# A change to a kernel

A Trainium2 kernel in raw Bass. Each change is traced through the code before it is run; then its result is given, and at the end why.

## The inputs

From the reference program:

~~~python
D_MODEL = 1024
BATCH = 1
SEQ = 1024
DEPTH = 1
MIX_DIM = D_MODEL
RWKV_HEADS = 8
RWKV_HEAD_DIM = 64
RWKV_DIM = RWKV_HEADS * RWKV_HEAD_DIM
LORA_W = 64
LORA_A = 64
LORA_G = 128
DIFF_HEADS = 4
DIFF_HEAD_DIM = 64
DIFF_DIM = DIFF_HEADS * 2 * DIFF_HEAD_DIM
RWKV_COLS = 3 * RWKV_DIM + LORA_W + LORA_A + LORA_G
DIFF_COLS = 3 * DIFF_DIM
IN_COLS = RWKV_COLS + DIFF_COLS
Q_BLOCK = 128
D_FF = 2816
CONV_WIDTH = 3
DECAY_SCALE = math.exp(-0.5)
RWKV_LN_EPS = 64e-5
NORM_EPS = 1e-6
SUBLN_EPS = 1e-5
NEG_INF = -1e30
CHUNK = 64
HEAD_DIM = 64
H_FOX = 8
H_CHK = 8
W_FOX = H_FOX * HEAD_DIM
W_CHK = H_CHK * HEAD_DIM
LEFT_CHUNKS = 8
MAX_REL = 128
N_REL = 2 * MAX_REL + 1
N_BRANCH = 2
D_FF_2 = 4 * D_MODEL
EPS = 1e-6
NEG = -1e30
N_IN = 3 * W_FOX + H_FOX + 3 * W_CHK + N_BRANCH * D_MODEL
SPLITS = tuple(np.cumsum([W_FOX, W_FOX, W_FOX, H_FOX, W_CHK, W_CHK, W_CHK]).tolist())
_drawn_inputs = setup_inputs
def setup_inputs(seed=0):
    out = dict(first_inputs(seed))
    for name, value in second_inputs(seed + 1).items():
        if name != "x":
            out[name + "_2"] = value
    return out
def setup_inputs(seed=0):
    import zlib
    import numpy as np
    out = dict(_drawn_inputs(seed))
    spreads = {}
    factors = {'k_k': 8.0,
     'ln_x_b': 5.452,
     'lambda_q1': 8.0,
     'conv_b': 3.24,
     'norm1_2': 8.0,
     'rel_bias_2': 3.632,
     'norm2_2': 4.076,
     'final_norm_2': 2.673}
    for name, (base, spread) in spreads.items():
        noise = np.random.default_rng([zlib.crc32(name.encode()), seed]).standard_normal(out[name].shape)
        drawn = base * np.exp(spread * noise) if base else spread * noise
        out[name] = __import__('jax').numpy.asarray(drawn.astype(out[name].dtype))
    for name, factor in factors.items():
        out[name] = (out[name] * factor).astype(out[name].dtype)
    return out
~~~

## The kernel

This version passes the check below. Parts that the changes do not touch are left out, as marked.

~~~python
import math
from contextlib import ExitStack
import numpy as np
import concourse.bass as bass
from concourse import mybir
F32 = mybir.dt.float32
F32R = mybir.dt.float32r
ALU = mybir.AluOpType
ACT = mybir.ActivationFunctionType
AX_X = mybir.AxisListType.X
P = 128
T = 1024
D = 1024
KT = D // P
TT = T // P
HALF = 512
# ... lines 17 to 21 left out
FF_TILES = D_FF // P
FF2_TILES = 4096 // P
IN_TILES = 26
# ... lines 25 to 61 left out
DOWN1 = FF_TILES // 2
# ... lines 63 to 66 left out
        self.sem, self.names, self.at = sem, names, 0
# ... lines 68 to 71 left out
    def done(self, instruction, name):
        assert self.names[self.at % len(self.names)] == name, (name, self.names[self.at % len(self.names)])
        self.at += 1
        instruction.then_inc(self.sem, 1)
    def wait(self, eng, name, j):
        eng.wait_ge(self.sem, j * len(self.names) + (len(self.names) + self.index[name] + 1))
# ... lines 78 to 82 left out
def build_program(nc, a, out):
    ctx = ExitStack()
    with ctx:
        base = 16512
        KB = 1024
        def at(name, offset_kb, shape, dt=F32):
            return nc.alloc_sbuf_tensor_at(name, shape, dt, offset=base + int(offset_kb * KB))
# ... lines 90 to 93 left out
        xh = at("xh", 0, [P, KT, T], F32R)
        xl = at("xl", 32, [P, KT, T], F32R)
# ... lines 96 to 101 left out
        spread_odd = at("spread_odd", 207, [P, P])
        ones = at("ones", 207.5, [P, 32])
        headones = at("headones", 206.25, [P, P])
# ... lines 105 to 110 stand in the diff
        y = at("y", 112, [P, KT, T])
        xin = at("xin", 112, [P, TT, D])
        shifted = at("shifted", 148, [P, T + 8])
# ... lines 114 to 125 left out
        dh_last = at("dh_last", 0, [P, 2, D], F32R)
        dl_last = at("dl_last", 8, [P, 2, D], F32R)
# ... lines 128 to 144 left out
        def bank2(slot):
            return ps[:, 2 * slot:2 * slot + 2, :]
        residual = dram("residual", (KT, P, T))
# ... lines 148 to 208 left out
        osb1 = [at("osb1_0", 156.25, [P, TT, P]), at("osb1_1", 200, [P, TT, P])]
        pbuf1 = at("pbuf1", 161.25, [P, 3, 2, T])
        ost1 = at("ost1", 128, [P, 2, HALF], F32R)
        ost1_lo = at("ost1_lo", 140, [P, 2, HALF], F32R)
        sq_out = at("sq_out", 102, [P, P])
# ... lines 214 to 220 stand in the diff
        ls = at("ls", 128, [P, 2, T], F32R)
        qs2 = at("qs2", 88, [P, 2, T], F32R)
# ... lines 223 to 244 left out
        src_ready = sem("src_ready")
        src_stored = [sem(f"src_stored{s}") for s in range(2)]
        x_hi = sem("x_hi")
        x_sq = sem("x_sq")
        x_lo = sem("x_lo")
# ... lines 250 to 259 left out
        evac_done = sem("evac_done")
# ... lines 261 to 265 left out
        def col(name, i, n=1):
            return cols[:, COL[name] + i:COL[name] + i + n]
# ... lines 268 to 284 left out
        def unit_products(pe, n, s, ready=None, first=False, x=None, before=None):
            hi, lo = x or (xh, xl)
            pe.wait_ge(w_lo, n + 1)
            if not first:
                pe.wait_ge(evac_done, n - 1)
            for kt in range(KT):
                if before is not None:
                    before(kt)
                if ready is not None:
                    pe.wait_ge(x_lo, ready + kt + 1)
# ... lines 295 to 303 left out
        def square_act(act, q, tile):
            if q >= 2:
                act.wait_ge(ss_done, q - 1)
            nc.scalar.activation(sq[:, q % 2, :], tile, ACT.Square).then_inc(x_sq, 1)
# ... lines 308 to 315 left out
        def square_sum_pe(pe, q):
            if q and q % KT == 0:
                pe.wait_ge(stat_root, q // KT)
            pe.wait_ge(x_sq, q + 1)
            quarter_sums(sq[:, q % 2, :], q % KT == 0, q % KT == KT - 1).then_inc(ss_done, 1)
        def post_sums_pe(pe, q):
# ... lines 322 to 324 left out
            pe.wait_ge(x_sq, q + KT)
            quarter_sums(sq[:, 1, :], False, True).then_inc(ss_done, 1)
        spread = bank2(3)
        def spread_pe(pe, k):
            pe.wait_ge(rstd_ready, k + 1)
            for w, half in ((spread_even, 0), (spread_odd, 1)):
                for r in range(2):
                    mm = nc.tensor.matmul(ps[:, 6 + r, half * T // 4:(half + 1) * T // 4], w[ROWS[r], :], root[ROWS[r], :],
# ... lines 333 to 337 left out
        def square_sum_dve(dve, q):
            dve.wait_ge(x_sq, q + 1)
            if q % KT == 0:
                if q:
                    dve.wait_ge(stat_root, q // KT)
                nc.vector.tensor_copy(ss[:, :], sq[:, q % 2, :]).then_inc(ss_done, 1)
            else:
# ... lines 345 to 358 stand in the diff
                square_sum_dve(dve, q)
        def apart(eng):
            eng.sem_inc(marks, 1)
        def stat_root_act(act, k):
            act.wait_ge(ss_done, KT * (k + 1))
            nc.scalar.activation(root[:, :], ps[:, STAT_BANK, 0:T // 4], ACT.Sqrt, bias=small[:, 0:1], scale=1.0 / D)\
                .then_inc(stat_root, 1)
        def stat_reciprocal(dve, k):
            dve.wait_ge(stat_root, k + 1)
            nc.vector.reciprocal(root[:, :], root[:, :]).then_inc(rstd_ready, 1)
        def paced_units(pe, n, s, r0, q0, k):
            def products(u, kt):
                t = (s + u) % 2
                return three_products(2 * t, wh[:, t, kt, :], wl[:, t, kt, :], xh[:, kt, :], xl[:, kt, :],
                                      kt == 0, kt == KT - 1)
            for kt in range(KT):
                square_sum_pe(pe, q0 + kt)
                if kt == 0:
                    pe.wait_ge(w_lo, n + 1)
                    pe.wait_ge(evac_done, n - 1)
                pe.wait_ge(x_lo, r0 + kt + 1)
                mm = products(0, kt)
                if kt == 3:
                    pe.wait_ge(w_lo, n + 2)
                    pe.wait_ge(evac_done, n)
# ... lines 384 to 431 left out
        out_act = Steps(sem("out_act"), ["square", "root", "ln0", "ln1", "hi"])
        out_dve = Steps(sem("out_dve"), ["sum", "mean", "center", "var", "rr", "norm", "gate0", "gate1"])
        out_pool = Steps(sem("out_pool"), ["lo"])
# ... lines 435 to 443 left out
        def prepare_pe(pe, j, what):
            mm = nc.tensor.matmul
            if what == "lora0" or what == "lora1":
# ... lines 447 to 457 left out
                elif h == 1:
# ... lines 459 to 467 left out
        def scores_of_block(pe, j, b):
            if b == 0:
# ... lines 470 to 477 stand in the diff
                    t = slice(b * P + r * CHUNK, b * P + (r + 1) * CHUNK)
                    ins = tile64(ps[ROWS[r], 4 * hh + 2 * g, i * P:(i + 1) * P], bt[ROWS[hh], t],
# ... lines 480 to 784 left out
        def ln_act(act, j):
            for h in range(2):
                out_pe.wait(act, f"tY{h}", j)
                out_act.done(fn_act(y_mix[:, h * HALF:(h + 1) * HALF], ps[:, out_bank(j) + 4 * h, :], ACT.Identity,
                                    bias=col("ln_x_b", j), scale=col("ln_x_w", j)), f"ln{h}")
# ... lines 790 to 849 left out
        def prepare_dve(dve, j, what):
            tt, stt = nc.vector.tensor_tensor, nc.vector.scalar_tensor_tensor
            done = pre_dve.done
            k = rkv_of(j, 1)
            if what == "sum":
                pre_act.wait(dve, "w1", j)
                pre_act.wait(dve, "Pi", j - 1)
                pre_sum.done(nc.vector.tensor_tensor_scan(css[:, :], chunk_mask[:, :], sg[:, :], 0.0, ALU.mult, ALU.add), "css")
                pre_sum.wait(dve, "css", j)
                pre_sum.done(tt(sg[:, :], css[:, :], sg[:, :], ALU.subtract), "cp")
            elif what == "clamp":
                pre_root.wait(dve, "r1", j)
                done(nc.vector.tensor_scalar(kb[:, :], kb[:, :], 1e-12, None, ALU.max), "clamp")
                pre_dve.wait(dve, "clamp", j)
            elif what[:2] == "rc":
                part = kb[:, int(what[2]) * (T // 4):(int(what[2]) + 1) * (T // 4)]
                done(nc.vector.reciprocal(part, part), what)
            elif what == "keys":
                pre_dve.wait(dve, "rc3", j)
                pre_norm.wait(dve, "n1", j)
                done(stt(out=kk[:, :], in0=k, scalar=col("k_k", j), in1=kb[:, :], op0=ALU.mult, op1=ALU.mult), "kk")
                pre_dve.wait(dve, "kk", j)
                pre_act.wait(dve, "a1", j)
                done(tt(kb[:, :], kk[:, :], iclr[:, :], ALU.mult), "kb")
            elif what == "mixed":
                pre_dve.wait(dve, "kb", j)
                done(nc.vector.tensor_scalar(iclr[:, :], iclr[:, :], 1.0, col("k_a", j), ALU.subtract, ALU.mult), "ka")
                pre_dve.wait(dve, "ka", j)
                done(stt(out=k, in0=iclr[:, :], scalar=1.0, in1=k, op0=ALU.add, op1=ALU.mult), "km")
            elif what == "decayed":
                pre_act.wait(dve, "Pp", j)
                rw_pe.wait(dve, "SK1", j - 1)
                rw_dve.wait(dve, "G1", j - 1)
                done(stt(out=ar[:, :, 0, :], in0=blocks(kk[:, :]), scalar=-1.0, in1=blocks(sg[:, :]), op0=ALU.mult,
                         op1=ALU.mult), "A")
                done(tt(ar[:, :, 1, :], blocks(rkv_of(j, 0)), blocks(dec[:, :]), ALU.mult), "R")
                pre_pool.wait(dve, "Kh", j - 1)
                done(tt(bt[:, :], kb[:, :], dec_inv[:, :], ALU.mult), "Bt")
            else:
                pre_dve.wait(dve, "km", j)
                done(tt(ktl[:, :], k, dec_inv[:, :], ALU.mult), "Kt")
                rw_pool.wait(dve, "pcI", j - 1)
                done(nc.vector.tensor_copy(pc[:, 0:T // CHUNK], dec[:, CHUNK - 1:T:CHUNK]), "pc")
        def scores_dve(dve, j):
            tt = nc.vector.tensor_tensor
# ... lines 895 to 928 left out
        def gate_dve(dve, j):
            for h in range(2):
                out_pe.wait(dve, f"gate{h}", j)
                out_act.wait(dve, f"ln{h}", j)
                part = slice(h * HALF, (h + 1) * HALF)
                out_dve.done(nc.vector.tensor_tensor(y_mix[:, part], ps[:, out_bank(j) + 4 * h, :], y_mix[:, part], ALU.mult),
                             f"gate{h}")
        def center_dve(dve, j):
            tt = nc.vector.tensor_tensor
# ... lines 938 to 957 left out
        def rwkv_dve(dve, j):
            tt = nc.vector.tensor_tensor
# ... lines 960 to 1013 left out
        def key_ends_pool(pool, j):
            tt = nc.gpsimd.tensor_tensor
# ... lines 1016 to 1021 left out
        def prepare_pool(pool, j):
            tt = nc.gpsimd.tensor_tensor
# ... lines 1024 to 1033 left out
        def rwkv_pool(pool, j):
            tt = nc.gpsimd.tensor_tensor
# ... lines 1036 to 1084 left out
        def d1_names():
            pe, act, dve = ["tv00", "s00", "tv01", "s01"], ["vt00", "vt01", "ex000", "ex001"], ["sl0", "mx000", "mx001"]
            for b in range(HEADS1 + 1):
                if b < HEADS1:
                    act.append(f"sc{b}0")
                    dve += [f"rl{b}0", f"w{b}0"]
                if b:
                    dve.append(f"os{b - 1}7")
# ... lines 1093 to 1099 stand in the diff
                dve += [f"mx{b}1{m}" for m in range(2)] + [f"pb{b}0"]
                for n in range(TT):
                    more = n + 2 < TT
                    if more:
# ... lines 1104 to 1110 stand in the diff
                        dve += [f"mx{b}{n + 2}{m}" for m in range(2)]
                    pe += [f"t{b}{n}{g}" for g in groups1(n)]
                    act.append(f"pt{b}{n}0")
# ... lines 1114 to 1119 left out
                        dve.append(f"os{b}{n - 1}")
                    if n in (2, 3) and b:
                        dve.append(f"lo{b - 1}{n - 2}")
# ... lines 1123 to 1128 stand in the diff
                        act.append(f"sq{b}{n - 1}")
                    if n == TT - 1 and b + 1 < HEADS1:
                        pe += [f"tv{b + 1}0", f"s{b + 1}0", f"tv{b + 1}1"]
# ... lines 1132 to 1137 left out
        d1_pe, d1_act, d1_dve = (Steps(sem(name), names)
                                 for name, names in zip(("d1_pe", "d1_act", "d1_dve"), d1_names()))
# ... lines 1140 to 1152 left out
        def stage1_free(eng, u):
            if u == 0:
                eng.wait_ge(src_stored[1], 16 * 4)
# ... lines 1156 to 1159 left out
        def d1_program_pe(pe):
# ... lines 1161 to 1163 left out
            def fill(count):
                for _ in range(count):
# ... lines 1166 to 1168 left out
                    kt, part, h = k // 6, k % 6 // 2, k % 2
                    if k == 0:
                        pe.wait_ge(w_lo, n + 1)
                        pe.wait_ge(evac_done, n if u < 12 else n - 1)
# ... lines 1173 to 1179 left out
            def bank_free(use):
                for steps, name in turned[0]:
                    steps.wait(pe, name, 0)
                turned[0] = use
            def scores(b, n):
                if n == 0:
                    pe.wait_ge(d1_loaded, 160 * (b + 1))
                if n:
                    d1_dve.wait(pe, f"mx{b}{n - 1}1", 0)
                elif b:
                    d1_dve.wait(pe, f"mx{b - 1}{TT - 1}1", 0)
# ... lines 1191 to 1200 left out
            def turn_values(b, h):
                bank_free([(d1_act, f"vt{b}{h}")])
# ... lines 1203 to 1206 left out
            def turn(b, n, g):
                d1_dve.wait(pe, f"pb{b}{n}", 0)
                bank_free([(d1_dve if g else d1_act, f"pt{b}{n}{g}")])
                for k in range(4 * g, min(4 * g + 4, n + 1)):
                    ins = nc.tensor.transpose(ps[:, 4, (k - 4 * g) * P:(k - 4 * g + 1) * P],
# ... lines 1212 to 1218 stand in the diff
                d1_pe.done(ins, f"to{b}{h}")
            def output(b, n):
                d1_act.wait(pe, f"pt{b}{n}0", 0)
                if n >= 4:
                    d1_dve.wait(pe, f"pt{b}{n}1", 0)
                d1_act.wait(pe, f"vt{b}1", 0)
                if n:
                    d1_dve.wait(pe, f"os{b}{n - 1}", 0)
                elif b:
                    d1_dve.wait(pe, f"os{b - 1}{TT - 1}", 0)
# ... lines 1229 to 1235 left out
            pe.wait_ge(evac_done, FIRST1)
# ... lines 1237 to 1265 left out
            d1_dve.wait(pe, f"os{b}{TT - 1}", 0)
# ... lines 1267 to 1273 left out
        def d1_program_act(act):
            fn = nc.scalar.activation
            def values(b):
                for h in range(2):
# ... lines 1278 to 1280 left out
                    d1_act.done(fn(vt1[b % 2][:, 4 * h:4 * h + 4, :], ps[:, 4, :], ACT.Copy), f"vt{b}{h}")
            def exps(b, n):
                size = (n + 1) * P
                for m in range(2):
                    d1_dve.wait(act, f"mx{b}{n}{m}", 0)
                    part = pbuf1[:, (TT * b + n) % 3, m, 0:size]
                    d1_act.done(fn(part, part, ACT.Exp, scale=-1.0, bias=negmax1[:, n, m:m + 1],
                                   accum_out=rowsum1[:, n, m:m + 1]), f"ex{b}{n}{m}")
            def scale(b, n):
                part = pbuf1[:, (TT * b + n) % 3, 0, 0:(n + 1) * P]
                d1_dve.wait(act, f"rl{b}{n}", 0)
                d1_act.done(fn(part, part, ACT.Copy, scale=rowsum1[:, n, 0:1]), f"sc{b}{n}")
            def square(b, n):
# ... lines 1294 to 1303 stand in the diff
                d1_act.done(fn(ost1[:, h, :], ps[:, 4, :], ACT.Copy, scale=small[:, 4:5]), f"ot{b}{h}")
            def store(b):
                d1_act.wait(act, f"ot{b}1", 0)
                act.dma_start(parked1[b, 0], ost1[:, :, :].bitcast(F32).rearrange("p h n -> p (h n)"))\
                    .then_inc(parked1_stored, 16)
                d1_dve.wait(act, f"lo{b}1", 0)
# ... lines 1310 to 1313 left out
            for b in range(HEADS1):
                scale(b, 0)
# ... lines 1316 to 1360 left out
        def d1_program_dve(dve):
            tt, stt = nc.vector.tensor_tensor, nc.vector.scalar_tensor_tensor
            shifts = []
            def slope(b):
                if b:
                    d1_dve.wait(dve, f"mx{b - 1}{TT - 1}1", 0)
# ... lines 1367 to 1369 left out
            def maxima(b, n):
# ... lines 1371 to 1373 left out
                if step >= 3:
                    ob, on = divmod(step - 3, TT)
                    d1_pe.wait(dve, f"t{ob}{on}{on // 4}", 0)
                d1_dve.wait(dve, f"sl{b}", 0)
# ... lines 1378 to 1382 left out
            def inverse(b, n):
                d1_act.wait(dve, f"ex{b}{n}1", 0)
                d1_dve.done(nc.vector.reciprocal(rowsum1[:, n, :], rowsum1[:, n, :]), f"rl{b}{n}")
                d1_dve.wait(dve, f"rl{b}{n}", 0)
                d1_dve.done(tt(weight1[:, n:n + 1], rowsum1[:, n, 1:2], small[:, 2:3], ALU.mult), f"w{b}{n}")
            def combine(b, n):
                d1_act.wait(dve, f"sc{b}{n}", 0)
                d1_dve.wait(dve, f"w{b}{n}", 0)
                p = pbuf1[:, (TT * b + n) % 3, :, 0:(n + 1) * P]
                d1_dve.done(stt(out=p[:, 0, :], in0=p[:, 1, :], scalar=weight1[:, n:n + 1], in1=p[:, 0, :],
                                op0=ALU.mult, op1=ALU.add), f"pb{b}{n}")
            def output(b, n):
                d1_pe.wait(dve, f"o{b}{n}", 0)
# ... lines 1396 to 1406 stand in the diff
                                in1=ost1[:, h, :].bitcast(F32), op0=ALU.mult, op1=ALU.subtract), f"lo{b}{h}")
            def evac(u):
# ... lines 1409 to 1411 left out
                elif u == 12:
                    d1_pe.wait(dve, f"o{HEADS1 - 1}{TT - 1}", 0)
                elif u:
                    dve.wait_ge(stage_ready, u)
                nc.vector.tensor_tensor(shifted_of(u), bank2(fill_slot(u)), rstd[:, :], ALU.mult)\
                    .then_inc(evac_done, 1)
# ... lines 1418 to 1420 left out
            def shift(count=None):
                for u in shifts[:count]:
                    tile = ORDER1[FIRST1 + u]
                    dve.wait_ge(evac_done, FIRST1 + u + 1)
# ... lines 1425 to 1437 left out
                    stt(out=stage1[:, u % 2, :], in0=diff_t[:, :], scalar=col("mu_shift", tile),
# ... lines 1439 to 1445 left out
            for b in range(HEADS1):
                inverse(b, 0)
                if b:
                    output(b - 1, TT - 1)
# ... lines 1450 to 1457 stand in the diff
                        maxima(b, n + 2)
                    if n >= 4:
# ... lines 1460 to 1462 left out
                        d1_dve.done(nc.vector.tensor_copy(pt1[:, n % 2, HALF:HALF + size], ps[:, 4, 0:size]), f"pt{b}{n}1")
                    if n:
                        output(b, n - 1)
                    if n in (2, 3) and b:
# ... lines 1467 to 1472 stand in the diff
                    if n == TT - 1 and b + 1 < HEADS1:
                        slope(b + 1)
# ... lines 1475 to 1478 left out
            normed(b)
# ... lines 1480 to 1483 left out
            for what in ("clamp", "rc0", "rc1", "rc2", "rc3", "sum"):
                prepare_dve(dve, 0, what)
# ... lines 1486 to 1493 stand in the diff
        def d1_loads(sp, b):
            if b:
# ... lines 1496 to 1659 left out
        def a2_program_pe(pe):
# ... lines 1661 to 1663 left out
            def fill(count):
                for _ in range(count):
# ... lines 1666 to 1668 left out
                    kt, part, h = k // 6, k % 6 // 2, k % 2
# ... lines 1670 to 1722 left out
            def outputs(b, pair):
# ... lines 1724 to 1731 left out
                for kb in range(old[0], new[-1] + 1):
                    lo = 0 if kb in old else P
                    hi = 2 * P if kb in new else P
# ... lines 1735 to 1771 left out
        def a2_program_act(act):
            fn = nc.scalar.activation
# ... lines 1774 to 1779 left out
            def exps(b, n):
                size = P * len(keys_of(b, n))
                for m in range(2):
                    a2_dve.wait(act, f"mx{b}{n}{m}", 0)
                    part = pbuf[:, (TT * b + n) % 3, m, 0:size]
                    a2_act.done(fn(part, part, ACT.Exp, scale=-1.0, bias=negmax2[:, n, m:m + 1],
                                   accum_out=rowsum2[:, n, m:m + 1]), f"ex{b}{n}{m}")
# ... lines 1787 to 1794 left out
            def store(b, h):
                part = slice(h * HALF, (h + 1) * HALF)
# ... lines 1797 to 1839 left out
        def a2_program_dve(dve):
            def maxima(b, n):
# ... lines 1842 to 1844 left out
                if step >= 3:
                    ob, on = divmod(step - 3, TT)
# ... lines 1847 to 1866 left out
            def low(b, h):
                a2_act.wait(dve, f"ot{b}{h}", 0)
                if b < PAIRS - 1:
                    dve.wait_ge(parked_stored[h], 32 * b)
                    lo, hi = ost_lo[:, h, :], ost[:, h, :]
                else:
                    part = slice(h * HALF, (h + 1) * HALF)
                    lo, hi = xl[:, b, part], xh[:, b, part]
# ... lines 1875 to 1887 left out
            for b in range(PAIRS):
                maxima(b, 1)
                for n in range(TT):
# ... lines 1891 to 1894 left out
                    for m in range(2):
                        part = pbuf[:, (TT * b + n) % 3, m, 0:size]
# ... lines 1897 to 1971 left out
        down_added = sem("down_added")
# ... lines 1973 to 2001 left out
        def post_add(dve, k, kt, gain, r0, q0):
# ... lines 2003 to 2005 left out
            dve.wait_ge(x_lo, r0 + kt - 1)
            dve.wait_ge(x_sq, q0 + kt - 1)
            dve.wait_ge(src_stored[s], 16 * ((r0 + kt) // 2))
# ... lines 2009 to 2018 left out
        def post_norm_act(act, k, r0, q0, pre_gain):
            for kt in range(KT):
                prep_act(act, r0 + kt, q0 + kt, pre_gain, (added, KT * k + kt + 1))
                act.dma_start(residual[kt], src[:, kt % 2, :]).then_inc(src_stored[kt % 2], 16)
        def post_norm_loads(sp, k):
            for s in range(2):
                sp.wait_ge(src_stored[s], 16 * 4 * (k + 1))
            for kt in range(KT):
                if kt >= 2:
                    sp.wait_ge(added, KT * k + kt - 1)
                sp.dma_start(hres[:, kt % 2, :], residual[kt]).then_inc(h_loaded[kt % 2], 16)
# ... lines 2030 to 2041 left out
        def split_last_hi(act, d, units):
            act.wait_ge(d_loaded, 16 * d + 16)
            act.wait_ge(mm_done, units)
            nc.scalar.activation(dh_last[:, :, :], draw[:, :, :], ACT.Copy).then_inc(d_hi, 1)
        def split_last_lo(pool, d):
# ... lines 2047 to 2070 stand in the diff
                                        lo[:, kt, :], kt == 0, kt == 1)
                mm.then_inc(down_done, 1)
        def turn_residual(pe, kt):
# ... lines 2074 to 2077 left out
            elif kt == 1:
# ... lines 2079 to 2090 left out
        def last_down_add(dve, d):
            dve.wait_ge(gain_loaded, 16)
            for m in range(TT + 1):
                if m < TT:
                    dve.wait_ge(down_done, KT * d + m + 2)
                    nc.vector.tensor_tensor(y[:, m, :], bank2(2 + m % 2), y[:, m, :], ALU.add).then_inc(down_added, 1)
                if m:
                    t = m - 1
                    dve.wait_ge(out_root, m)
                    nc.vector.reciprocal(token_rstd[:, t:t + 1], token_ss[:, t:t + 1]).then_inc(out_rstd, 1)
# ... lines 2101 to 2104 left out
        def token_roots_act(act, d):
            for m in range(TT):
                act.wait_ge(down_added, KT * d + m + 2)
# ... lines 2108 to 2110 left out
                nc.scalar.activation(token_ss[:, m:m + 1], token_ss[:, m:m + 1], ACT.Sqrt, bias=small[:, 0:1],
                                     scale=1.0 / D).then_inc(out_root, 1)
        def add_one(dve, d, m):
            dve.wait_ge(down_done, KT * d + m + 2)
            nc.vector.tensor_tensor(y[:, m, :], bank2(2 + m % 2), y[:, m, :], ALU.add).then_inc(down_added, 1)
# ... lines 2116 to 2121 left out
        def y_squares_act(act, d, q0):
            for m in range(KT):
                act.wait_ge(down_added, KT * d + m + 2)
                square_act(act, q0 + m, y[:, m, :])
        ff1_act = Steps(sem("ff1_act"), [f"{x}{t}" for t in range(2) for x in ("cg", "cv", "ge", "h")])
        ff1_dve = Steps(sem("ff1_dve"), [f"{x}{t}" for t in range(2) for x in ("ag", "bg", "av", "bv", "m", "l")])
        ff2_act = Steps(sem("ff2_act"), [f"h{t}" for t in range(2)])
        ff2_dve = Steps(sem("ff2_dve"), [f"{x}{t}" for t in range(2) for x in ("r", "l")])
        def ff1_dve_chunk(dve, c, par, d=None, last=None):
# ... lines 2131 to 2173 left out
        def ff1_act_chunk(act, c, par, last=False, begun=False):
            for t in range(2):
                if t and not last:
                    split_down_hi(act, c)
                for r, x in enumerate("gv"):
# ... lines 2179 to 2189 left out
                    ff1_act.done(nc.scalar.activation(cb[:, r, :], ub[:, r, 2:T + 2], ACT.Identity,
                                                      scale=col_at("conv_w", 2 * 2 * FF_TILES + tile),
                                                      bias=col_at("conv_b", tile)), f"c{x}{t}")
# ... lines 2193 to 2200 left out
        def ff2_dve_chunk(dve, c, par, d=None, last=None):
# ... lines 2202 to 2225 left out
        def ff2_act_chunk(act, c, par, last=False, first=False):
            for t in range(2):
# ... lines 2228 to 2234 left out
                ff2_dve.wait(act, f"r{t}", c)
                act.wait_ge(down_done, KT * (DOWN1 - 1 + c) + 1)
# ... lines 2237 to 2243 left out
        def _(sp):
# ... lines 2245 to 2267 left out
            def lora_weights(j):
                pre_pe.wait(sp, "i1", j - 1)
                sp.dma_start(lora_w[0:64, :], a["w_decay_up"][:, j * P:(j + 1) * P]).then_inc(lora_w_ready, 16)
                sp.dma_start(lora_w[64:128, :], a["w_iclr_up"][:, j * P:(j + 1) * P]).then_inc(lora_w_ready, 16)
# ... lines 2272 to 2278 left out
                out_pe.wait(sp, "gate1", j - 1)
                sp.dma_start(gate_w[:, :], a["w_gate_up"][:, j * P:(j + 1) * P]).then_inc(gate_w_ready, 16)
# ... lines 2281 to 2291 stand in the diff
            gate_weights(RWKV_TILES - 1)
            d1_reload(sp)
# ... lines 2294 to 2299 left out
            with sp.Fori(0, DOWN1 - 1) as c:
# ... lines 2301 to 2304 left out
            c = DOWN1 - 1
# ... lines 2306 to 2310 left out
            sp.wait_ge(down_done, KT * DOWN1 + 1)
            post_norm_loads(sp, 1)
            sp.wait_ge(x_lo, 17)
            sp.dma_start(small[0:FOX_HEADS, 5:6], a["forget_bias"]).then_inc(fa_loaded, 16)
# ... lines 2315 to 2376 left out
            gain = a["final_gain"]
# ... lines 2378 to 2390 left out
        def _(pool):
# ... lines 2392 to 2454 left out
            pool.wait_ge(x_lo, 16)
# ... lines 2456 to 2466 left out
            pool.wait_ge(x_lo, 24)
# ... lines 2468 to 2495 left out
            split_last_lo(pool, DOWN1 + DOWN2 - 1)
        @block.scalar
        def _(act):
            for steps in (pre_act, pre_root, sc_act, rw_act, out_act, d1_act, a2_act, ff1_act,
                          ff2_act):
                steps.start(act)
            act.wait_ge(cols_ready, 16)
            nc.scalar.activation(small[:, 4:5], col("diff_subln", 0), ACT.Copy, scale=1.0 - LAM_INIT)\
# ... lines 2504 to 2507 left out
            for kt in range(KT):
                s = kt % 2
# ... lines 2510 to 2516 stand in the diff
                s = u % 2
                split_hi(act, u + 2, s)
                act.wait_ge(evac_done, u + 1)
# ... lines 2520 to 2533 left out
            for kt in range(KT):
# ... lines 2535 to 2538 left out
                nc.scalar.activation(y[:, kt, :], bank2(n % 2), ACT.Copy).then_inc(evac_done, 1)
                act.wait_ge(evac_done, n + 1)
# ... lines 2541 to 2563 left out
            nc.scalar.activation(fa_abs[:, :], fa_abs[:, :], ACT.Exp, scale=-1.0).then_inc(fa_act, 1)
            act.wait_ge(fa_act, 2)
            nc.scalar.activation(fa_abs[:, :], fa_abs[:, :], ACT.Ln, bias=ones[0:FOX_HEADS, 0:1]).then_inc(fa_act, 1)
# ... lines 2567 to 2569 left out
            for u in range(QKV2):
                k = u % 2
                split_hi(act, U_QKV2 + 2 + u, (U_QKV2 + k) % 2)
                act.wait_ge(evac_done, U_QKV2 + 1 + u)
# ... lines 2574 to 2606 left out
        def _(pe):
# ... lines 2608 to 2615 left out
            for kt in range(KT + 2):
                if kt < KT:
                    if kt % 4 == 0:
                        pe.wait_ge(x_loaded[kt // 4], 16 * TT // 2)
                    if kt >= 2:
                        pe.wait_ge(src_ready, kt - 1)
# ... lines 2622 to 2626 left out
                if k >= 0:
# ... lines 2628 to 2630 left out
                    pe.wait_ge(x_lo, k + 1)
                    mm = three_products(0, wh[:, 0, k, :], wl[:, 0, k, :], xh[:, k, :], xl[:, k, :], k == 0, k == KT - 1)
            mm.then_inc(mm_done, 1)
            pe.wait_ge(src_ready, KT)
# ... lines 2635 to 2652 left out
            def up_chunk(c, h):
                for k in range(4):
                    if k == 2:
                        down_products(pe, ff1_dve, c - 1, c - 1, h)
                    unit_products(pe, U_UP + 4 * c + k, k % 2)
            with pe.Fori(0, DOWN1 // 2 - 1) as i:
                for h in range(2):
                    up_chunk(2 * i + 1 + h, h)
            up_chunk(DOWN1 - 2, 0)
# ... lines 2662 to 2668 stand in the diff
            unit_products(pe, U_QKV2 + 1, U_FA % 2)
            with pe.Fori(1, QKV2 // 2) as i:
                for k in range(2):
                    unit_products(pe, U_QKV2 + 2 * i + k, (U_QKV2 + k) % 2)
            a2_program_pe(pe)
            for m in range(KT):
# ... lines 2675 to 2677 left out
                pe.wait_ge(evac_done, n - 1 if m else n)
                for kt in range(KT):
                    if m == 0 and kt < PAIRS - 1:
                        pe.wait_ge(park_loaded[kt], 32)
                    elif m == 0:
                        a2_dve.wait(pe, f"xl{PAIRS - 1}1", 0)
# ... lines 2684 to 2700 left out
            token_products(pe, ff2_dve, 0, DOWN1, 0)
            unit_products(pe, U_UP2 + 3, (U_UP2 + 3) % 2)
            def chunk(c, h):
                for k in range(2):
                    if k:
                        token_products(pe, ff2_dve, c - 1, DOWN1 - 1 + c, h)
# ... lines 2707 to 2709 left out
                for h in range(2):
                    chunk(2 * i + 1 + h, h)
            c = DOWN2 - 1
# ... lines 2713 to 2719 stand in the diff
                          ff2_dve):
                steps.start(dve)
            dve.sem_inc(down_added, 1)
# ... lines 2723 to 2740 left out
            nc.vector.tensor_copy(small[:, 2:3], ps[:, 4, 0:1]).then_inc(lam_dve, 1)
            dve.wait_ge(cols_ready, 16)
            for kt in range(KT + 1):
# ... lines 2744 to 2758 stand in the diff
                stage1_free(dve, u)
                if u < 4:
                    nc.vector.scalar_tensor_tensor(out=stage1[:, k, :], in0=bank2(k), scalar=0.125, in1=rstd[:, :],
                                                   op0=ALU.mult, op1=ALU.mult).then_inc(evac_done, 1)
                else:
                    nc.vector.tensor_tensor(stage1[:, k, :], bank2(k), rstd[:, :], ALU.mult).then_inc(evac_done, 1)
# ... lines 2765 to 2773 left out
            for s in range(2):
                dve.wait_ge(src_stored[s], 16 * 8)
# ... lines 2776 to 2791 left out
            for s in range(2):
                dve.wait_ge(src_stored[s], 16 * 12)
            nc.vector.tensor_tensor(fa[:, :], ps[0:FOX_HEADS, 0:2, :].rearrange("p a n -> p (a n)"),
                                    rstd[0:FOX_HEADS, :], ALU.mult).then_inc(evac_done, 1)
            dve.wait_ge(fa_loaded, 16)
            dve.wait_ge(evac_done, U_FA + 1)
            nc.vector.tensor_scalar(fa[:, :], fa[:, :], small[0:FOX_HEADS, 5:6], None, ALU.add).then_inc(fa_dve, 1)
# ... lines 2799 to 2807 left out
            for u in range(QKV2):
# ... lines 2809 to 2811 left out
                if u % 12 < 4:
                    nc.vector.scalar_tensor_tensor(out=stage[:, k, :], in0=bank2(n % 2), scalar=0.125, in1=rstd[:, :],
                                                   op0=ALU.mult, op1=ALU.mult).then_inc(evac_done, 1)
                else:
                    nc.vector.tensor_tensor(stage[:, k, :], bank2(n % 2), rstd[:, :], ALU.mult)\
                        .then_inc(evac_done, 1)
# ... lines 2818 to 2882 left out
~~~

## The check

Each version is built for the chip and then run in the instruction-level simulator with its race detector on. The run must end, and the outputs must be finite and agree with the reference within bounds. A version can fail by a data race, a semaphore race, a deadlock, NaN or inf, wrong values, a read of memory that it has not written, or a refusal by the build. The simulator fills memory that was never written with NaN and refuses most reads of bytes that still belong to an earlier tile.

## Change 1, to the kernel above

~~~diff
--- before.py
+++ after.py
@@ -105,6 +105,7 @@
         small = at("small", 206.75, [P, 64])
         rstd = at("rstd", 144, [P, T])
         src = at("src", 184, [P, 2, T])
+        src_first = [src[:, 0, :], src[:, 1, :], at("src2", 157, [P, T])[:, :], at("src3", 161, [P, T])[:, :]]
         sq = at("sq", 192, [P, 2, T])
         ss = at("ss", 200, [P, T])
         root = at("root", 200, [P, T // 4])
@@ -214,7 +215,7 @@
         negmax1 = at("negmax1", 102.5, [P, TT, 2])
         rowsum1 = at("rowsum1", 102.625, [P, TT, 2])
         weight1 = at("weight1", 102.75, [P, TT])
-        osq1 = at("osq1", 102.875, [P, TT])
+        osq1 = [at("osq1_0", 102.875, [P, TT]), at("osq1_1", 102.90625, [P, TT])]
         hs1 = at("hs1", 165, [P, 2, T], F32R)
         ls1 = at("ls1", 173, [P, 2, T], F32R)
         hs = at("hs", 120, [P, 2, T], F32R)
@@ -345,14 +346,14 @@
                 dve.wait_ge(ss_done, q)
                 nc.vector.tensor_tensor(ss[:, :], ss[:, :], sq[:, q % 2, :], ALU.add).then_inc(ss_done, 1)
         def prep_act(act, r, q, gain, ready):
-            kt, s = r % KT, r % 2
+            kt, tile = r % KT, src_first[r % 4] if r < KT else src[:, r % 2, :]
             act.wait_ge(ready[0], ready[1])
-            nc.scalar.activation(xh[:, kt, :], src[:, s, :], ACT.Identity, scale=col(gain, kt)).then_inc(x_hi, 1)
-            square_act(act, q, src[:, s, :])
+            nc.scalar.activation(xh[:, kt, :], tile, ACT.Identity, scale=col(gain, kt)).then_inc(x_hi, 1)
+            square_act(act, q, tile)
         def prep_dve(dve, r, q, gain, sums=False):
-            kt, s = r % KT, r % 2
+            kt, tile = r % KT, src_first[r % 4] if r < KT else src[:, r % 2, :]
             dve.wait_ge(x_hi, r + 1)
-            nc.vector.scalar_tensor_tensor(out=xl[:, kt, :], in0=src[:, s, :], scalar=col(gain, kt),
+            nc.vector.scalar_tensor_tensor(out=xl[:, kt, :], in0=tile, scalar=col(gain, kt),
                                            in1=xh[:, kt, :].bitcast(F32), op0=ALU.mult, op1=ALU.subtract)\
                 .then_inc(x_lo, 1)
             if sums:
@@ -470,8 +471,8 @@
                 pre_dve.wait(pe, "Bt", j)
                 if j:
                     rw_dve.wait(pe, "G1", j - 1)
-                else:
-                    pe.wait_ge(evac_done, IN_TILES)
+            elif b == 4 and j == 0:
+                pe.wait_ge(evac_done, IN_TILES)
             g, i = b // 4, b % 4
             for hh in range(2):
                 for r in range(2):
@@ -1093,7 +1094,7 @@
                     act.append(f"sq{b - 1}7")
                 if b == HEADS1:
                     act += [f"root{b - 1}", f"ot{b - 1}0", f"ot{b - 1}1"]
-                    dve += [f"rr{b - 1}"] + [f"on{b - 1}{i}" for i in range(TT)] + [f"lo{b - 1}0", f"lo{b - 1}1"]
+                    dve += [f"rr{b - 1}", f"on{b - 1}", f"lo{b - 1}0", f"lo{b - 1}1"]
                     pe += [f"to{b - 1}0", f"to{b - 1}1"]
                     break
                 act += [f"ex{b}1{m}" for m in range(2)]
@@ -1104,7 +1105,6 @@
                         pe.append(f"s{b}{n + 2}")
                     if n == 1 and b:
                         act.append(f"root{b - 1}")
-                        dve += [f"rr{b - 1}"] + [f"on{b - 1}{i}" for i in range(TT)]
                     if n + 1 < TT:
                         dve += [f"rl{b}{n + 1}", f"w{b}{n + 1}"]
                     if more:
@@ -1123,6 +1123,8 @@
                     if n + 1 < TT:
                         act.append(f"sc{b}{n + 1}")
                         dve.append(f"pb{b}{n + 1}")
+                    if n == 1 and b:
+                        dve += [f"rr{b - 1}", f"on{b - 1}"]
                     if more:
                         act += [f"ex{b}{n + 2}{m}" for m in range(2)]
                     if n:
@@ -1212,7 +1214,7 @@
                                               pbuf1[:, (TT * b + n) % 3, 0, k * P:(k + 1) * P], ident[:, :])
                 d1_pe.done(ins, f"t{b}{n}{g}")
             def turn_output(b, h):
-                d1_dve.wait(pe, f"on{b}{TT - 1}", 0)
+                d1_dve.wait(pe, f"on{b}", 0)
                 bank_free([(d1_act, f"ot{b}{h}"), (d1_dve, f"lo{b}{h}")])
                 for i in range(4):
                     ins = nc.tensor.transpose(ps[:, 4, i * P:(i + 1) * P], osb1[b % 2][:, 4 * h + i, :], ident[:, :])
@@ -1294,10 +1296,10 @@
                 d1_dve.wait(act, f"os{b}{n}", 0)
                 if n or b:
                     d1_act.wait(act, f"sq{b}{n - 1}" if n else f"sq{b - 1}{TT - 1}", 0)
-                d1_act.done(fn(sq_out[:, :], osb1[b % 2][:, n, :], ACT.Square, accum_out=osq1[:, n:n + 1]), f"sq{b}{n}")
+                d1_act.done(fn(sq_out[:, :], osb1[b % 2][:, n, :], ACT.Square, accum_out=osq1[b % 2][:, n:n + 1]), f"sq{b}{n}")
             def root(b):
                 d1_act.wait(act, f"sq{b}{TT - 1}", 0)
-                d1_act.done(fn(osq1[:, :], osq1[:, :], ACT.Sqrt, bias=small[:, 3:4], scale=1.0 / P), f"root{b}")
+                d1_act.done(fn(osq1[b % 2][:, :], osq1[b % 2][:, :], ACT.Sqrt, bias=small[:, 3:4], scale=1.0 / P), f"root{b}")
             def output(b, h):
                 d1_pe.wait(act, f"to{b}{h}", 0)
                 act.wait_ge(parked1_stored, 32 * b)
@@ -1396,11 +1398,10 @@
                 d1_dve.done(nc.vector.tensor_copy(osb1[b % 2][:, n, :], ps[:, 5, n % 4 * P:n % 4 * P + P]), f"os{b}{n}")
             def normed(b):
                 d1_act.wait(dve, f"root{b}", 0)
-                d1_dve.done(nc.vector.reciprocal(osq1[:, :], osq1[:, :]), f"rr{b}")
+                d1_dve.done(nc.vector.reciprocal(osq1[b % 2][:, :], osq1[b % 2][:, :]), f"rr{b}")
                 d1_dve.wait(dve, f"rr{b}", 0)
-                for i in range(TT):
-                    part = osb1[b % 2][:, i, :]
-                    d1_dve.done(nc.vector.tensor_scalar(part, part, osq1[:, i:i + 1], None, ALU.mult), f"on{b}{i}")
+                part = osb1[b % 2][:, :, :]
+                d1_dve.done(tt(part, part, osq1[b % 2][:, :].unsqueeze(2).broadcast_to([P, TT, P]), ALU.mult), f"on{b}")
             def low(b, h):
                 d1_act.wait(dve, f"ot{b}{h}", 0)
                 d1_dve.done(stt(out=ost1_lo[:, h, :], in0=ps[:, 4, :], scalar=small[:, 4:5],
@@ -1450,8 +1451,6 @@
                 maxima(b, 1)
                 combine(b, 0)
                 for n in range(TT):
-                    if n == 1 and b:
-                        normed(b - 1)
                     if n + 1 < TT:
                         inverse(b, n + 1)
                     if n + 2 < TT:
@@ -1467,6 +1466,8 @@
                         low(b - 1, n - 2)
                     if n + 1 < TT:
                         combine(b, n + 1)
+                    if n == 1 and b:
+                        normed(b - 1)
                     shift()
                     for u in ENDS1.get((b, n), ()):
                         evac(u)
@@ -1486,8 +1487,8 @@
             evac(12)
             prepare_dve(dve, 0, "keys")
             prepare_dve(dve, 0, "mixed")
+            prepare_dve(dve, 0, "decayed")
             evac(13)
-            prepare_dve(dve, 0, "decayed")
             scores_dve(dve, 0)
             strict_scores_dve(dve, 0)
             shift()
@@ -2047,24 +2048,27 @@
             pool.wait_ge(d_hi, d + 1)
             nc.gpsimd.tensor_tensor(dl_last[:, :, :], draw[:, :, :], dh_last[:, :, :].bitcast(F32), ALU.subtract)\
                 .then_inc(d_lo, 1)
-        def down_products(pe, steps, c, d, par, hi=None, lo=None):
+        def down_bank_free(pe, d, m, behind):
+            if m > 1:
+                pe.wait_ge(down_added, KT * d + m)
+            else:
+                pe.wait_ge(down_added, KT * d + (m if behind else 1))
+        def down_products(pe, steps, c, d, par, hi=None, lo=None, behind=False):
             hi, lo = hi or dh, lo or dl
             pe.wait_ge(d_lo, d + 2)
             steps.wait(pe, "l1", c)
             for m in range(KT):
-                if m != 1:
-                    pe.wait_ge(down_added, KT * d + max(m - 1, 0) + 1)
+                down_bank_free(pe, d, m, behind)
                 for kt in range(2):
                     mm = three_products(4 + 2 * (m % 2), hi[:, kt, m * P:(m + 1) * P], lo[:, kt, m * P:(m + 1) * P],
                                         fh[:, par, kt, :], fl[:, par, kt, :], kt == 0, kt == 1)
                 mm.then_inc(down_done, 1)
-        def token_products(pe, steps, c, d, par, hi=None, lo=None):
+        def token_products(pe, steps, c, d, par, hi=None, lo=None, behind=False):
             hi, lo = hi or dh, lo or dl
             pe.wait_ge(d_lo, d + 2)
             steps.wait(pe, "l1", c)
             for m in range(TT):
-                if m != 1:
-                    pe.wait_ge(down_added, KT * d + max(m - 1, 0) + 1)
+                down_bank_free(pe, d, m, behind)
                 t = slice(m * P, (m + 1) * P)
                 for kt in range(2):
                     mm = three_products(4 + 2 * (m % 2), fh[:, par, kt, t], fl[:, par, kt, t], hi[:, kt, :],
@@ -2281,11 +2285,13 @@
             lora_weights(0)
             gate_weights(0)
             d1_program_sp(sp)
+            lora_weights(1)
             for s in range(2):
                 sp.wait_ge(stage_stored[s], STAGES1)
             sp.wait_ge(mm_done, IN_TILES)
             for j in range(1, RWKV_TILES):
-                lora_weights(j)
+                if j >= 2:
+                    lora_weights(j)
                 rwkv_loads(j)
                 if j >= 2:
                     gate_weights(j - 1)
@@ -2510,7 +2516,9 @@
                 if kt == 4:
                     split_hi(act, 1, 1, first=True)
                 prep_act(act, kt, kt, "ln_attn_pre", (src_ready, kt + 1))
-                act.dma_start(residual[kt], src[:, s, :]).then_inc(src_stored[s], 16)
+                if kt >= 2:
+                    act.wait_ge(src_stored[s], 16 * (kt // 2))
+                act.dma_start(residual[kt], src_first[kt % 4]).then_inc(src_stored[s], 16)
             stat_root_act(act, 0)
             rstd_copy_act(act, 0)
             for u in range(FIRST1):
@@ -2662,7 +2670,7 @@
             for k in range(4):
                 unit_products(pe, U_UP + 4 * (DOWN1 - 1) + k, k % 2)
             down_products(pe, ff1_dve, DOWN1 - 2, DOWN1 - 2, 1)
-            down_products(pe, ff1_dve, DOWN1 - 1, DOWN1 - 1, 0, dh_last, dl_last)
+            down_products(pe, ff1_dve, DOWN1 - 1, DOWN1 - 1, 0, dh_last, dl_last, behind=True)
             post_sums_pe(pe, 24)
             spread_pe(pe, 3)
             paced_units(pe, U_FA, 0, 16, 32, 4)
@@ -2713,7 +2721,7 @@
             for k in range(2):
                 unit_products(pe, U_UP2 + 2 * c + k, (U_UP2 + k) % 2)
             token_products(pe, ff2_dve, c - 1, DOWN1 - 1 + c, (c - 1) % 2)
-            token_products(pe, ff2_dve, c, DOWN1 + c, c % 2, dh_last, dl_last)
+            token_products(pe, ff2_dve, c, DOWN1 + c, c % 2, dh_last, dl_last, behind=True)
         @block.vector
         def _(dve):
             for steps in (pre_dve, pre_sum, sc_dve, rw_dve, out_dve, d1_dve, a2_dve, ff1_dve,
@@ -2744,15 +2752,17 @@
                 s = kt % 2
                 if kt < KT:
                     dve.wait_ge(xt_done, kt + 1)
-                    if kt >= 2:
-                        dve.wait_ge(x_lo, kt - 1)
-                        dve.wait_ge(x_sq, kt - 1)
-                        dve.wait_ge(src_stored[s], 16 * (kt // 2))
-                    nc.vector.tensor_copy(src[:, s, :], bank2(1 + 2 * s)).then_inc(src_ready, 1)
+                    if kt >= 4:
+                        dve.wait_ge(x_lo, kt - 3)
+                        dve.wait_ge(x_sq, kt - 3)
+                        dve.wait_ge(src_stored[s], 16 * (kt // 2 - 1))
+                    nc.vector.tensor_copy(src_first[kt % 4], bank2(1 + 2 * s)).then_inc(src_ready, 1)
                 if kt:
                     prep_dve(dve, kt - 1, kt - 1, "ln_attn_pre")
             stat_reciprocal(dve, 0)
             dve.wait_ge(rstd_copied, 1)
+            for s in range(2):
+                dve.wait_ge(src_stored[s], 16 * 4)
             for u in range(FIRST1):
                 k = u % 2
                 dve.wait_ge(mm_done, u + 1)
~~~

### Trace

1. Hunks in order.
 - `src_first`: slots `src[:,0]`, `src[:,1]`, `src2` (157 to 161 KB), `src3` (161 to 165 KB).
 - `osq1` becomes two 32-byte-per-partition tiles.
 - `prep_act` and `prep_dve` pick their tile from `src_first` when `r < KT`.
 - `scores_of_block`: the wait for `evac_done` 26 moves from block 0 to block 4 when `j == 0`.
 - `d1_names`: eight `on` names become one, and `rr`, `on` move behind `pb{b}{n+1}`.
 - `turn_output`, `square`, `root` and `normed` follow these names and tiles. `normed` becomes one broadcast multiply and moves behind `combine`.
 - DVE runs "decayed" before `evac(13)`.
 - `down_bank_free` with `behind` replaces the bank wait in both down routines.
 - SP issues `lora_weights(1)` earlier.
 - The ACT store loop gets a `src_stored` wait.
 - DVE copies four tiles deep, then waits for all stores.

2. Are the four source slots reused safely? For kt 0 to 3 each slot is fresh. At kt=4 DVE waits `x_lo` 1, `x_sq` 1 and `src_stored[0]` 16. That covers `prep_dve(0)`, the square of 0 (with the earlier Identity on the same ACT queue) and store 0. At kt=6 the waits are 3, 3 and 32, which covers tile 2 and the second store on s=0. At kt=7 they are 4, 4 and `src_stored[1]` 32, tile 3. The counts match the slot `kt % 4`.

3. Can two stores fill one semaphore together? The Trainium skill (DMA page) warns that two DMAs in flight on one semaphore make intermediate counts meaningless. ACT now does `act.wait_ge(src_stored[s], 16 * (kt // 2))` for kt >= 2: at kt=2 it waits 16, at kt=4 it waits 32, at kt=6 it waits 48. One store per semaphore is in flight, so 16 and 32 are exact. ACT waits only on its own earlier DMAs there, so no cycle arises. PE waits `src_ready` kt-1 before reusing its transpose bank, and the copy out of bank `1 + 2*s` still gives that.

4. Who else uses 157 to 165 KB? `xin` ends at 144, `rstd` at 148, `shifted` (4128 bytes) just past 152. `osb1_0` starts at 156.25 and `pbuf1` at 161.25; both are written first by DVE in the attention program. Before the first evacuations DVE now waits `src_stored[s]` 64 for both s, so the last stores have read. Its own `prep_dve` calls are covered by the `mm_done` waits, since PE waits `x_lo` first, and `stat_reciprocal` follows all squares through `stat_root`. `hs1` starts exactly at 165. Declarations in the omitted ranges cannot be tested. Later preps have r of 8 or more and use the old pair; total stores remain four per semaphore, so later counts 64, 128 and 192 hold.

5. `osq1` bytes: 102.875 KB is 105344 and 102.90625 KB is 105376; eight floats are 32 bytes, so they touch without overlap. `weight1` ends at 105248. Why two are needed: `normed(b-1)` now runs after `output(b, 0)`, so `square(b, 0)` may write beside it. They differ in parity. For b+1, `square` waits `os{b+1}0`, whose count lies beyond `on{b-1}`. Closed.

6. Does the name sequence match the DVE program? Trip b=1, n=1: `inverse` gives rl12, w12; `maxima` gives mx130, mx131; `output(1,0)` gives os10; `combine` gives pb12; `normed(0)` gives rr0, on0. The list appends rl, w, mx, os, pb, then rr, on. At n=0 no `rr` or `on` is added; n=2 continues rl, w, mx, os, lo00, pb. The tail gives rr, on, lo0, lo1. All agree with the `done` assertion. ACT's `root` position is unchanged.

7. Could the later `normed` close a cycle? It stands behind `combine(b, 2)`, which needs `sc{b}2`, `rl{b}2` and `ex{b}2`. These need no `on{b-1}` unless ACT's `ot{b-1}0` precedes `sc{b}2` in its queue. The DVE `lo{b-1}0` is at n=2, `if n in (2, 3) and b`, before `combine(b, 3)`. With the turn on PE and `ot` on ACT at that same n, on0 comes first: `t{b}2` needs pb12, already earlier. The exact position of `to` and `ot` is in omitted lines.

8. Is the broadcast multiply legal and ordered? Input and output are [P, 8, 128] in SBUF, with the second input [P, 8] stretched with step 0; both start at partition 0, so the different-quadrant hazard does not arise. The reciprocal is waited for by `rr{b}`. The tile was completed through `os`, `sq7` and `root`. PE waits `on{b}`, and the in-place write has identical patterns. Closed.

9. Moved score wait. Blocks 0 to 3 have g=0, so the printed write hits banks 0 and 4; blocks 4 to 7 hit 2 and 6. `evac(12)` precedes "decayed" on DVE, and PE waits `Bt`, whose completion follows it in the strict FIFO. Only unit 13's bank pair stays open. It collides only if `fill_slot(13)` is slot 0 or 2; slots 1 and 3 are guarded at b=4. The body of `fill_slot` is omitted. The attention program uses banks 4 and 5 for turns and outputs, which fits filling elsewhere, but that is not proof.

10. "decayed" ahead of `evac(13)`: its waits are `Pp`, `SK1` and `G1` of j-1, `Kh` of j-1. None names evac 13; ACT's order before `Pp` is omitted. It writes `ar` and `bt` while PE's unit 13 may still read `xh`, `xl` and the weights. Overlap of those addresses cannot be decided from printed lines; `kk`, `kb` and `iclr` are also written before `evac(13)`. PE reaches block 4 after its own unit 13, and `evac(13)` needs no score, so no cycle shows.

11. Down banks. `down_added` starts at 1, and add (d, m) brings it to KT*d+m+2. For m=2 to 7 the wait is KT*d+m, equal to the old `max(m-1,0)+1`. With `behind`, m=0 waits KT*d, which is add (d-1, 6), the last reader of slot 2. m=1 waits KT*d+1, add (d-1, 7), the last reader of slot 3. Without `behind`, m=0 still waits KT*d+1. The old m=1 had no wait of its own, since m=0's wait for KT*d+1 covered it; now it has one, as needed with `behind`. Is `y[:, 0, :]` ordered between chunks on DVE? Count KT*d includes add (d-1, 0), and `down_done` carries that back. Closed for both routines; both `behind` calls follow the previous down call directly, so no other bank user comes between.

12. `lora_weights(1)` waits `i1` of tile 0 before overwriting `lora_w`; that count implies both earlier loads were consumed. It touches nothing guarded by `mm_done`, and the loop skips j=1, so the increments total the same. Whether `i1` depends on later SP work is not suggested: the first gate and lora loads precede it.

13. Weighing: every printed count closes. The riskiest new access is the set of block 0 to 3 scores in banks 0 and 4 beside unit 13, closed for the other pairs by `elif b == 4 and j == 0: pe.wait_ge(evac_done, IN_TILES)`. The early write of `ar` and `bt` is next. If either omitted address were wrong, a data race would come first. The forecast is a pass.

Verdict before the run: it passes the check (chance of passing: 75 in 100).

### Result

The version passed the check. It also gave the right result on a Trainium2 chip.

## Why change 1 passed

A near version failed with a semaphore race:

~~~text
SemaphoreRace: DVE (I-18050) waits for semaphore $107 src_stored0 >= 16, which can be met by Activation (I-1483) (incremented it to 16) and also by Activation (I-1492) (incremented it to 32): on hardware the wait may pass after either.
~~~

From that version to this one:

~~~diff
--- before.py
+++ after.py
@@ -216,5 +216,5 @@
         rowsum1 = at("rowsum1", 102.625, [P, TT, 2])
         weight1 = at("weight1", 102.75, [P, TT])
-        osq1 = at("osq1", 102.875, [P, TT])
+        osq1 = [at("osq1_0", 102.875, [P, TT]), at("osq1_1", 102.90625, [P, TT])]
         hs1 = at("hs1", 165, [P, 2, T], F32R)
         ls1 = at("ls1", 173, [P, 2, T], F32R)
@@ -1297,8 +1297,8 @@
                 if n or b:
                     d1_act.wait(act, f"sq{b}{n - 1}" if n else f"sq{b - 1}{TT - 1}", 0)
-                d1_act.done(fn(sq_out[:, :], osb1[b % 2][:, n, :], ACT.Square, accum_out=osq1[:, n:n + 1]), f"sq{b}{n}")
+                d1_act.done(fn(sq_out[:, :], osb1[b % 2][:, n, :], ACT.Square, accum_out=osq1[b % 2][:, n:n + 1]), f"sq{b}{n}")
             def root(b):
                 d1_act.wait(act, f"sq{b}{TT - 1}", 0)
-                d1_act.done(fn(osq1[:, :], osq1[:, :], ACT.Sqrt, bias=small[:, 3:4], scale=1.0 / P), f"root{b}")
+                d1_act.done(fn(osq1[b % 2][:, :], osq1[b % 2][:, :], ACT.Sqrt, bias=small[:, 3:4], scale=1.0 / P), f"root{b}")
             def output(b, h):
                 d1_pe.wait(act, f"to{b}{h}", 0)
@@ -1399,8 +1399,8 @@
             def normed(b):
                 d1_act.wait(dve, f"root{b}", 0)
-                d1_dve.done(nc.vector.reciprocal(osq1[:, :], osq1[:, :]), f"rr{b}")
+                d1_dve.done(nc.vector.reciprocal(osq1[b % 2][:, :], osq1[b % 2][:, :]), f"rr{b}")
                 d1_dve.wait(dve, f"rr{b}", 0)
                 part = osb1[b % 2][:, :, :]
-                d1_dve.done(tt(part, part, osq1[:, :].unsqueeze(2).broadcast_to([P, TT, P]), ALU.mult), f"on{b}")
+                d1_dve.done(tt(part, part, osq1[b % 2][:, :].unsqueeze(2).broadcast_to([P, TT, P]), ALU.mult), f"on{b}")
             def low(b, h):
                 d1_act.wait(dve, f"ot{b}{h}", 0)
@@ -2517,4 +2517,6 @@
                     split_hi(act, 1, 1, first=True)
                 prep_act(act, kt, kt, "ln_attn_pre", (src_ready, kt + 1))
+                if kt >= 2:
+                    act.wait_ge(src_stored[s], 16 * (kt // 2))
                 act.dma_start(residual[kt], src_first[kt % 4]).then_inc(src_stored[s], 16)
             stat_root_act(act, 0)
~~~

The easiest place to break was the source-store count. DVE's copy at kt=4 waits `src_stored[s]` for 16 before it refills the slot of tile 0. Stores 0 and 2 both add 16 to `src_stored[0]`.

In the kernel before the change, DVE waited for 16 before the copy at kt=2. Store 2 depends on that copy through `src_ready`, so store 0 had finished before store 2 was issued. With four slots that wait is gone.

The near version therefore let Activation I-1483 and I-1492 be in flight together. DVE I-18050's wait for 16 could be met by either, as the message says. That these are stores 0 and 2 is likely, since the message does not name kt.

The added lines `if kt >= 2:` and `act.wait_ge(src_stored[s], 16 * (kt // 2))` restore the order. ACT holds store 2 until the count is 16, store 4 until 32 and store 6 until 48. Stores 3, 5 and 7 do the same on the other semaphore.

The deciding rule is in the message and in the Trainium skill's DMA page: with two DMAs in flight on one semaphore, a partial count does not show which has landed.

The trace in hindsight. The forecast was right, and step 3 decided it: it asked whether two stores can fill one semaphore together and closed it with the new ACT wait, recounted as 16, 32 and 48. Step 2 gives the matching DVE waits, 16 at kt=4 and 32 at kt=6.

Steps 4, 7, 9, 10 and 12 rested partly on left-out lines. For the simulated program, the pass settles unit 13's bank pair against score blocks 0 to 3, the early writes of `ar` and `bt`, the position of `to` and `ot`, and the early `lora_weights(1)`. The chip gave the right result too, but that run does not prove each ordering. Step 13 named the score blocks as the riskiest access; the near failure was at the stores.

To carry over. When a buffer ring is deepened while its DMAs still share semaphores, check whether the removed reuse wait also kept successive DMAs on one semaphore apart. If it did, and a wait counts only the earlier DMA, the next DMA must again be ordered after the earlier full count or after the wait for that count, for example by a wait on the issuing engine.
